# A change to a kernel

A Trainium2 kernel in raw Bass. Each change is traced through the code before it is run; then its result is given, and at the end why.

## The inputs

From the reference program:

~~~python
D_MODEL = 1024
BATCH = 1
SEQ = 256
DEPTH = 2
HEAD_DIM = 64
EPS = 1e-6
MLA_HEADS = 8
MLA_NOPE = 64
MLA_ROPE = 32
MLA_V = 64
Q_LORA = 384
KV_LORA = 256
ROPE_THETA = 10000.0
Q_BLOCK = 128
DIL_HEADS = 8
DIL_PATTERNS = ((128, 1), (512, 4), (2048, 16))
DIL_BLOCK = max(w // d for (w, d) in DIL_PATTERNS)
MOBA_HEADS = 16
MOBA_BLOCK = 256
MOBA_TOPK = 3
MOBA_QCHUNK = 16
D_FF = 4 * D_MODEL
PLE_DIM = 256
N_EVEN = (DEPTH + 1) // 2
N_ODD = DEPTH // 2
EVEN_IN = Q_LORA + KV_LORA + MLA_ROPE + 3 * DIL_HEADS * HEAD_DIM
EVEN_MIX = MLA_HEADS * MLA_V + DIL_HEADS * HEAD_DIM
ODD_MIX = MOBA_HEADS * HEAD_DIM
GRID_W = 64
CTX_LEN = 256
CONV_W = 1024
CONV_K = 3
N_HEADS = 8
N_KV_HEADS = 2
HEAD_DIM_2 = 128
GROUP = N_HEADS // N_KV_HEADS
ROPE_AXIS_DIM = HEAD_DIM_2 // 2
ROPE_PAIRS = ROPE_AXIS_DIM // 2
ATTN_SCALE = HEAD_DIM_2 ** -0.5
GLA_HEADS = 4
GLA_DK = D_MODEL // 2
GLA_DV = D_MODEL
GLA_DKH = GLA_DK // GLA_HEADS
GLA_DVH = GLA_DV // GLA_HEADS
GLA_RANK = 16
def setup_inputs(seed=0):
    out = dict(first_inputs(seed))
    for name, value in second_inputs(seed + 1).items():
        if name != "x":
            out[name + "_2"] = value
    return out
def setup_inputs(seed=0):
    import zlib
    import numpy as np
    out = dict(_drawn_inputs(seed))
    spreads = {}
    factors = {'e_cq_norm': 8.0,
     'e_ckv_norm': 5.026,
     'e_qn_nope': 8.0,
     'e_qn_rope': 8.0,
     'e_kn_nope': 8.0,
     'e_kn_rope': 8.0,
     'e_dil_qn': 5.114,
     'e_dil_kn': 5.759,
     'o_qn': 7.651,
     'o_kn': 5.922,
     'ple_norm': 6.004,
     'g_pre_2': 3.747,
     'g_post_2': 7.265,
     'q_norm_g_2': 200.0,
     'k_norm_g_2': 200.0,
     'b_decay_fwd_2': 64.0,
     'b_decay_bwd_2': 64.0,
     'gla_norm_g_2': 200.0,
     'b_gate_2': 8.0}
    for name, (base, spread) in spreads.items():
        noise = np.random.default_rng([zlib.crc32(name.encode()), seed]).standard_normal(out[name].shape)
        drawn = base * np.exp(spread * noise) if base else spread * noise
        out[name] = jnp.asarray(drawn.astype(out[name].dtype))
    for name, factor in factors.items():
        out[name] = (out[name] * factor).astype(out[name].dtype)
    return out
~~~

## The kernel

This version passes the check below. Parts that the changes do not touch are left out, as marked.

~~~python
from contextlib import ExitStack
import concourse.bass as bass
from concourse import mybir
F32 = mybir.dt.float32
F32R = mybir.dt.float32r
I32 = mybir.dt.int32
ALU = mybir.AluOpType
ACT = mybir.ActivationFunctionType
AX = mybir.AxisListType.X
P = 128
D = 1024
KC = D // P
S = 256
# ... lines 14 to 79 left out
    for layer in range(2):
# ... lines 81 to 97 left out
GH, GDK, GDV, RANK = 4, 128, 256, 16
# ... lines 99 to 123 left out
    for layer in range(2):
# ... lines 125 to 141 left out
def mixer_kernel(nc, io, out):
    plan = weight_plan(io) + second_plan(io)
    quads = [(name, sizes(q)) for name, _, qs in plan for q in qs]
    with ExitStack() as ctx:
# ... lines 146 to 159 left out
        bank = [ctx.enter_context(nc.psum_tensor(f"bank{b}", [P, BLK], F32)) for b in range(8)]
# ... lines 161 to 330 left out
        g_min, g_abs, g_normed, piece_out, z_out = (sem(n) for n in ("g_min", "g_abs", "g_normed", "piece_out", "z_out"))
        g_outer, g_state, g_att, g_out, g_rows, g_turned = (sem(n) for n in ("g_outer", "g_state", "g_att", "g_out", "g_rows", "g_turned"))
# ... lines 333 to 430 left out
        def _(act):
# ... lines 432 to 639 left out
            for layer in range(2):
# ... lines 641 to 695 left out
                def gla_level(i, n):
                    half, m = LEVELS[n], tq // (2 * LEVELS[n])
                    act.wait_ge(g_apart, T.next(g_apart))
                    act.wait_ge(g_level, (layer * GH + i) * (1 + len(LEVELS)) + n)
                    q, key = (P2D[:, n % 2, k, 0:tq].rearrange("p (m e x) -> p e m x", e=2, x=half) for k in range(2))
                    nc.scalar.activation(q, apart(APART, 0, (TOK + half, 2), (2 * half, m), (1, half)), ACT.Exp)
                    nc.scalar.activation(key[:, 0, :, :], apart(APART, TOK, (2 * half, m), (1, half)), ACT.Exp, scale=-1.0)
                    nc.scalar.activation(key[:, 1, :, :], apart(APART, half, (2 * half, m), (1, half)), ACT.Exp, scale=-1.0).then_inc(g_decay, 1)
                def gla_squares(i):
                    act.wait_ge(g_out, layer * GH + i + 1)
                    for t in range(nq):
                        last = nc.scalar.activation(ON[:, t, :], bank[6 + t // 2][:, t % 2 * GDV:(t % 2 + 1) * GDV], ACT.Square, scale=GDV ** -0.5,
                                                    accum_out=GS[:, t:t + 1])
                    last.then_inc(g_squared, 1)
                def gla_gains(i):
                    for c in range(2):
                        act.wait_ge(g_turned, (layer * GH + i) * 2 + c + 1)
                        last = nc.scalar.activation(VG[:, 0:nq, bass.ds(i * GDV + c * P, P)], bank[6 + c][:, 0:tq].rearrange("p (t n) -> p t n", t=nq),
                                                    ACT.Copy, scale=col("gla_norm_g_2", layer * 2 + c))
                    last.then_inc(g_normed, 1)
                def gla_last(i):
                    act.wait_ge(g_level, (layer * GH + i) * (1 + len(LEVELS)) + len(LEVELS) - 1)
                    exps(LASTE[:, 0:tq], bank[0][:, 0:tq])
                pieces = [n for n, _ in quads].index(f"gh{layer}")
                steps0 = T.now(gemm_step)
                def taken(q, u):
                    act.wait_ge(gemm_step, steps0 + q * SLOTS + u + 1)
                    b = bank[2 + u % 2]
                    if u == 3 or q == GH:
                        src, dst, scale = b[:, 0:tq], ZRAW[q if q < GH else GH + u][:, 0:tq], 1.0
                    elif u == 0:
                        src, dst, scale = b[:, 0:tq], GQ[:, q * TOK:q * TOK + tq], GDK ** -0.5
                    else:
                        src, dst, scale = b[:, :].rearrange("p (t n) -> p t n", t=2), VG[:, 2 * u - 2:2 * u, q * GDV:(q + 1) * GDV], 1.0
                    nc.scalar.activation(dst, src, ACT.Copy, scale=scale).then_inc(piece_out, 1)
                def next_hi(q, *slots):
                    for slot in slots:
                        act.wait_ge(gemm_step, steps0 + q * SLOTS + (3 if slot in (1, 2) and q < GH else slot + 1))
                        hi_unit(slot, *order[pieces + q + 1][slot])
                gla_abs(6)
                gla_logs()
                taken(0, 0)
                next_hi(0, 0)
                taken(0, 1)
                gla_tiles(0, 1, 2, 3)
                gla_pair(0, 0, 0, 1)
                gla_turned()
                taken(0, 2)
                next_hi(0, 1, 2)
                gla_pair(0, 0, 2, 3)
                for i in range(GH - 1):
                    if i:
                        gla_gains(i - 1)
                    taken(i, 3)
                    next_hi(i, 3)
                    gla_abs()
                    gla_level(i, 2)
                    gla_level(i, 3)
                    gla_logs()
                    taken(i + 1, 0)
                    next_hi(i + 1, 0)
                    gla_pair(i, 2, 0, 1, 2, 3)
                    taken(i + 1, 1)
                    gla_last(i)
                    gla_tiles(0, 1, 2, 3)
                    gla_squares(i)
                    gla_pair(i + 1, 0, 0, 1)
                    gla_turned()
                    gla_pair(i + 1, 0, 2, 3)
                    taken(i + 1, 2)
                    next_hi(i + 1, 1, 2)
                gla_gains(GH - 2)
                taken(GH - 1, 3)
                next_hi(GH - 1, 3)
                gla_level(GH - 1, 2)
                gla_level(GH - 1, 3)
                taken(GH, 0)
                next_hi(GH, 0)
                gla_pair(GH - 1, 2, 0, 1, 2, 3)
# ... lines 775 to 788 stand in the diff
                    nc.scalar.activation(SIGZ[:, z * TOK:z * TOK + tq], ZRAW[z][:, 0:tq], ACT.Sigmoid).then_inc(sig_done, 1)
                def sigmoid_g(b, rooms=G):
                    def work(j, base):
                        if j == 1 and b == 2:
                            act.wait_ge(z_read, layer + 1)
                        if j < 2 and b == 1:
                            act.wait_ge(bt_ready, layer * 10 + 3 + j)
                        if j < 2:
                            for c in range(4):
                                act.wait_ge(gemm_step, base + 4 * (SLOTS - 1) + c + 1)
                                nc.scalar.activation(rooms[j][:, c, 0:tq], bank[c][:, 0:tq], ACT.Sigmoid,
                                                     bias=col("b_gate_2", (layer * 3 + b) * KC + j * 4 + c)).then_inc(bank_free[c], 1)
                        if j == 1 and b == 1 and layer == 0:
                            act.wait_ge(inputs_ready, 2)
                            load_decay(1)
                            act.dma_start(MASK, io["mask"]).then_inc(mask_in, 16)
                    return work
                segment(f"mgc{layer}", [4] * 4, sigmoid_g(2, GC))
                def square_heads(room, count, w):
                    def work(j, base):
                        block = j
                        for c in range(count):
                            act.wait_ge(gemm_step, base + count * (SLOTS - 1) + c + 1)
                            nc.scalar.activation(room[:, bass.ds(block * 4 * TOK + c * TOK, w)], bank[c][:, 0:w], ACT.Square).then_inc(a_sq, 1)
                    return work
                segment(f"k{layer}", [AKV], square_heads(SQK, AKV, TOK))
                segment(f"q{layer}", [4, 4], square_heads(SQQ, 4, tq))
                segment(f"v{layer}", [4])
                def exps_of(r):
                    act.wait_ge(a_max, T.next(a_max))
                    for t in range(nq):
                        dst, src = (PL[:, r, t, :], bank[3 * r + t][:, :]) if t < NT else \
                            (PC[:, r, t - NT, :], bank[3 * r + 2][:, (t - NT) * S:(t - NT + 1) * S])
                        last = nc.scalar.activation(dst, src, ACT.Exp, bias=NM[:, r, t:t + 1], scale=SCL[:, r, t:t + 1],
                                                    accum_out=DN[:, r, t:t + 1])
                    last.then_inc(a_exp, 1)
                def turned_out(r):
                    act.wait_ge(a_turned, T.next(a_turned))
                    for t in range(NT):
                        last = nc.scalar.activation(PLT[:, r, :, t * P:(t + 1) * P],
                                                    bank[3 * r + t][:, :].rearrange("p (s n) -> p s n", s=TT), ACT.Copy)
                    if nq > NT:
                        last = nc.scalar.activation(PCT[:, r, :, :].rearrange("p s (t n) -> p s t n", t=NT),
                                                    bank[3 * r + 2][:, :].rearrange("p (t s n) -> p s t n", t=NT, s=NT), ACT.Copy)
                    last.then_inc(a_pt, 1)
                pieces_a = [n for n, _ in quads].index(f"za{layer}")
                steps1 = T.now(gemm_step)
                def gate_taken(u):
                    act.wait_ge(gemm_step, steps1 + u + 1)
                    nc.scalar.activation(ZA[u][:, 0:tq], bank[7][:, 0:tq], ACT.Copy).then_inc(z_out, 1)
                    hi_unit(u % SLOTS, *order[pieces_a + u // SLOTS + 1][u % SLOTS])
                gate_taken(0)
                for n in range(AH + 1):
                    if n:
                        turned_out((n - 1) % 2)
                    if n < AH:
                        exps_of(n % 2)
                    for u in GATE_DONE[n]:
                        gate_taken(u)
                T.next(gemm_step, 2 * SLOTS)
                act.drain()
                for u in range(KC):
                    nc.scalar.activation(SIGA[u // 4][:, u % 4, 0:tq], ZA[u][:, 0:tq], ACT.Sigmoid).then_inc(sig_done, 1)
                segment(f"mgb{layer}", [4] * 4, sigmoid_g(1, GA))
                def conv_z(j, base):
                    if j == 3:
                        sigmoid_z(SIGC, 1)(j, base)
# ... lines 856 to 894 left out
        def _(dve):
# ... lines 896 to 1263 left out
            def x_scale(v):
                dve.wait_ge(x_ss, T.next(x_ss))
                V.tensor_scalar(XSS[:, v, :], XSS[:, v, :], EPS, None, ALU.add)
                drain()
                rsqrt(XRS[:, v, :], XSS[:, v, :], nt1[:, 0:NT])
                for t in range(NT):
                    V.tensor_scalar(DIAGX[:, v, t, :], ident, XRS[:, v, t:t + 1], None, ALU.mult)
# ... lines 1271 to 1281 left out
            for layer in range(2):
# ... lines 1283 to 1294 left out
                lo(1)
                add_rows(base, 2 * SLOTS, slice(BLK, D), 2)
                lo(1)
                quad_done()
                quad_done()
                norm_split((2, 3), 0)
                def modulation(i, k, c):
                    if c == 0:
                        dve.wait_ge(ada_landed[k % ADA_BUFS], T.next(ada_landed[k % ADA_BUFS], 16))
                    n = 2 * (k % SLOTS) + c
                    w = ADA[k % ADA_BUFS][:, c * ADA_W:(c + 1) * ADA_W]
                    for v in range(2):
                        a, s = ACC[v][:, bass.ds(i * 2 * ADA_W + k // SLOTS * ADA_W, ADA_W)], CTMP[:, 2 * n + v:2 * n + v + 1]
                        last = V.tensor_scalar(a, w, s, None, ALU.mult) if n == 0 else \
                            V.scalar_tensor_tensor(a, w, s, a, ALU.mult, ALU.add)
                    if c:
                        last.then_inc(ada_used, 1)
                    drain()
                def relu_squares(j):
                    for c in range(4):
                        dve.wait_ge(bank_free[c], T.next(bank_free[c]) + 1)
                        V.tensor_tensor(SQU[:, c % 2, :], RELU[:, c, :], RELU[:, c, :], ALU.mult)
                        drain()
                        dve.wait_ge(hid_ready, T.next(hid_ready))
                        V.tensor_tensor(ATL[:, 4 * j + c, S:2 * S], SQU[:, c % 2, :], ATH[:, 4 * j + c, S:2 * S], ALU.subtract) \
                            .then_inc(u_ready, 1)
                def add_hidden(b):
                    for t in range(NT):
                        dve.wait_ge(acc_open, T.next(acc_open))
                        V.scalar_tensor_tensor(h[:, t, b * BLK:(b + 1) * BLK], bank[4 + 2 * b + t][:, :], RS2[:, t:t + 1],
                                               h[:, t, b * BLK:(b + 1) * BLK], ALU.mult, ALU.add)
                    drain().then_inc(h_ready, 1)
                for i in range(FF_STEPS):
                    parts = iter([(k, c) for k in range(8) for c in range(2)])
                    def part():
                        modulation(i, *next(parts))
                    lo(SLOTS - 1, part)
                    relu_squares(0)
                    if i == 0:
                        norm_scale(1)
                        V.tensor_tensor(RS2, RSH[:, 2:4], RSH[:, 2:4], ALU.mult)
                    lo(1, part)
                    lo(SLOTS - 1, part)
                    relu_squares(1)
                    lo(1, part)
                    lo(SLOTS, part)
                    if i < FF_STEPS - 1:
                        lo(SLOTS, part)
                    else:
                        add_hidden(0)
                        lo(2, part)
                        norm_split((0, 1), 0)
                        lo(1, part)
                        part()
                        drain().then_inc(ada_acc, 1)
                        add_hidden(1)
                        lo(1)
                    T.next(gemm_step, SLOTS * 12)
                base = T.now(gemm_step)
                rows_out(lambda t: PROJ[:, t, 0:BLK], base, 2, 0)
                lo(2)
                rows_out(lambda t: PROJ[:, t, BLK:D], base, SLOTS, 2)
                norm_split((2, 3), 0)
                norm_scale(2)
                V.tensor_copy(RS2, RSH[:, 2:4]).then_inc(rs_ready, 1)
                lo(2)
# ... lines 1361 to 1367 stand in the diff
                V.tensor_tensor(MOD[:, layer, 0:late, :], MOD[:, layer, 0:late, :], b_ada[:, 0:late, :].to_broadcast([P, late, 2]), ALU.add)
                V.tensor_tensor(MOD[:, layer, late:3 * KC, :], bank[0][:, 0:2 * MOD_STEP].rearrange("p (c v) -> p c v", v=2),
                                b_ada[:, late:3 * KC, :].to_broadcast([P, MOD_STEP, 2]), ALU.add).then_inc(bank_free[0], 1)
                T.next(bank_free[0])
                drain()
                mod = MOD[:, layer, :, :]
                for v in range(2):
                    g0, g1 = (COL[:, COLS[n][0] + layer * KC:COLS[n][0] + (layer + 1) * KC] for n in ("g_pre_2", "g_post_2"))
# ... lines 1376 to 1381 stand in the diff
                    if b and layer:
                        lo(1)
                        x_split(1)
                        lo(1)
                    else:
                        lo(SLOTS - 2 - layer)
                        if b:
                            norm_split((0, 1), S)
                    lo(1)
                    for t in range(NT):
                        n = 2 * (1 - b) + t
                        dve.wait_ge(bank_free[n], T.next(bank_free[n]) + 1)
                        g, a = GATE[:, t, b * BLK:(b + 1) * BLK], h[:, t, b * BLK:(b + 1) * BLK]
                        V.tensor_tensor(g, g, PROJ[:, t, b * BLK:(b + 1) * BLK], ALU.mult)
                        drain()
                        V.tensor_tensor(a, a, g, ALU.add)
                    drain().then_inc(h_ready, 1)
                    lo(1)
                    quad_done()
            x_scale(0)
            drain().then_inc(x_diag, 1)
            def split(dst, val, done):
                hi, lo = dst
                drain()
                V.tensor_copy(hi, val)
                drain()
                return V.tensor_tensor(lo, val, hi, ALU.subtract).then_inc(done, 1)
            def groups(n, body, count=4, per=None):
                base = T.now(gemm_step)
                lo(SLOTS - 1)
                for c in range(count):
                    dve.wait_ge(gemm_step, base + count * (SLOTS - 1) + c + 1)
                    body(n, c)
                lo(1)
                T.next(gemm_step, SLOTS * count)
            def group_blocks(n, body):
                for i in range(n):
                    groups(i, body)
            def freed(ins, c):
                ins.then_inc(bank_free[c], 1)
                T.next(bank_free[c])
            for layer in range(2):
                tq = TOK if layer == 0 else S
                nq = tq // P
                sides = ((0, slice(0, S)), (1, slice(S, TOK)))
                x_split(0)
                V.memset(RA[2 * RANK:2 * RANK + 1, :], 1.0)
                groups(0, lambda n, c: freed(V.tensor_copy(GK[:, c * TOK:(c + 1) * TOK], bank[XBANKS[1][c]][:, :]), XBANKS[1][c]))
                groups(0, lambda n, c: freed(V.tensor_copy(RA[0:2 * RANK, :], bank[c][0:2 * RANK, :]), c), 1)
                def gate_block(i, room, times):
                    def silu(n, c):
                        dve.wait_ge(sig_done, T.next(sig_done))
                        z = room[:, bass.ds(n * 4 * TOK + c * TOK, tq)] if n is not None else room[:, c * TOK:c * TOK + tq]
                        freed(V.tensor_tensor(z, z, bank[c][:, 0:tq], ALU.mult), c)
                    whole = room[:, 0:4 * TOK] if room is SIGC else room[:, bass.ds(i * 4 * TOK, 4 * TOK)]
                    groups(None if room is SIGC else i, silu)
                    drain()
                    w = whole.rearrange("p (c n) -> p c n", c=4)[:, :, 0:tq]
                    times(w)
                    split((BTH[:, bass.ds(i * 4, 4), 0:tq], BTL[:, bass.ds(i * 4, 4), 0:tq]), w, bt_ready)
                    drain()
                dve.wait_ge(mask_in, 16 * (layer + 1))
                drain()
                nb = tq // S
                orders = [TILES[d] for d in range(2)]
                def gla_min(b0=2):
                    dve.wait_ge(g_pre, T.next(g_pre))
                    V.tensor_scalar(P1[:, 1, 1, :], bank[b0 + 1][:, :], 0.0, None, ALU.min).then_inc(g_min, 1)
                    dve.wait_ge(g_abs, T.next(g_abs, 2) - 1)
                    V.tensor_scalar(P1[:, 1, 0, :], bank[b0][:, :], 0.0, None, ALU.min).then_inc(g_min, 1)
                def gla_decays(i):
                    hi, lo_ = LAS[i % 2][:, 0, :, :, :], LAS[i % 2][:, 1, :, :, :]
                    la = LOGS.rearrange("p d (t n) -> p d t n", t=TT)
                    drain()
                    dve.wait_ge(g_logs, T.next(g_logs))
                    V.tensor_tensor(LOGS, P1[:, 1, :, :], LOGS, ALU.subtract)
                    drain()
                    V.tensor_copy(hi, la)
                    drain()
                    V.tensor_tensor(lo_, la, hi, ALU.subtract).then_inc(g_la, 1)
                def gla_keys(i):
                    dve.wait_ge(g_exp, T.next(g_exp, 4))
                    key = GK[:, bass.ds(i * TOK, TOK)].rearrange("p (o n) -> p o n", o=1).to_broadcast([P, 2, TOK])
                    V.tensor_tensor(LOGS, LOGS, key, ALU.mult).then_inc(g_keys, 1)
                def gla_apart(n):
                    half = LEVELS[n]
                    m = tq // (2 * half)
                    whole, middle = ((TOK, 2), (2 * half, m), (1, 2 * half)), ((TOK - 1, 2), (2 * half, m), (0, 2 * half))
                    V.tensor_tensor(apart(APART, 0, *whole), apart(SUMS, 0, *whole), apart(SUMS, half, *middle), ALU.subtract).then_inc(g_apart, 1)
                def gla_level(n, i):
                    q, key = (a[:, bass.ds(i * TOK, tq)] for a in (GQ, GK))
                    if n == 0:
                        dve.wait_ge(piece_out, (layer * (GH + 1) + i) * SLOTS + 1)
                    if n == len(LEVELS) - 1:
                        dve.wait_ge(g_exp, T.next(g_exp))
                        for d in range(2):
                            o, x = (a.rearrange("p (t x two) -> p t x two", t=nq, two=2)[:, :, :, 1 - d] for a in (LAST[:, 0:tq], q))
                            e = LASTE[:, 0:tq].rearrange("p (t d x) -> p t d x", t=nq, d=2)[:, :, d, :]
                            last = V.scalar_tensor_tensor(o, e, 0.5, x, ALU.mult, ALU.mult)
                        last.then_inc(g_pair, 1)
                        return
                    if n // 2 == 1:
                        dve.wait_ge(g_decay, T.next(g_decay))
                        if n == 2:
                            gla_apart(3)
                        for k, x in ((0, q), (1, key)):
                            e = P2D[:, n % 2, k, 0:tq]
                            last = V.tensor_tensor(e, e, x, ALU.mult)
                        last.then_inc(g_pair, 1)
                        return
                    if n % 2 == 0:
                        dve.wait_ge(g_exp, T.next(g_exp, nq))
                    for k, x in ((0, q), (1, key)):
                        e = P2[:, n % 2, 0:nq, k, :]
                        last = V.tensor_tensor(e, e, x.rearrange("p (t n) -> p t n", n=P), ALU.mult)
                    last.then_inc(g_pair, 1)
                def gla_place(m):
                    drain()
                    dve.wait_ge(g_level, T.next(g_level))
                    V.memset(TMPA, 0.0)
                    mask = MASK[:, m * P:(m + 1) * P].rearrange("p (o n) -> p o n", o=1).to_broadcast([P, nq, P])
                    V.copy_predicated(ATT[:, 0:tq].rearrange("p (t n) -> p t n", t=nq), mask,
                                      bank[4 + m % 2][:, 0:tq].rearrange("p (t n) -> p t n", t=nq)).then_inc(g_att, 1)
                def gla_states():
                    dve.wait_ge(g_outer, T.next(g_outer))
                    V.tensor_copy(STATE[:, :, 0, :], bank[4][:, :].rearrange("p (d v) -> p d v", d=2)).then_inc(g_state, 1)
                    drain()
                    dve.wait_ge(g_qb, T.next(g_qb))
                    dve.wait_ge(g_outer, T.next(g_outer))
                    for d, o in enumerate(orders):
                        last = V.scalar_tensor_tensor(STATE[:, d, 1, :], STATE[:, d, 0, :], EBL[:, d, o[1]:o[1] + 1], bank[5][:, d * GDV:(d + 1) * GDV], ALU.mult, ALU.add)
                    last.then_inc(g_state, 1)
                    drain()
                    dve.wait_ge(g_outer, T.next(g_outer))
                    for d, o in enumerate(orders):
                        last = V.scalar_tensor_tensor(STATE[:, d, 2, :], STATE[:, d, 1, :], EBL[:, d, o[2]:o[2] + 1],
                                                      bank[2][:, d * GDV:(d + 1) * GDV], ALU.mult, ALU.add)
                    last.then_inc(g_state, 1)
                def gla_roots():
                    dve.wait_ge(g_squared, T.next(g_squared))
                    V.tensor_scalar(GS[:, 0:nq], GS[:, 0:nq], EPS, None, ALU.add)
                    drain()
                    rsqrt(GR[:, 0:nq], GS[:, 0:nq], GT[:, 0:nq])
                def gla_rows():
                    o = [bank[6 + t // 2][:, t % 2 * GDV:(t % 2 + 1) * GDV] for t in range(nq)]
                    for t in range(nq):
# ... lines 1528 to 1535 stand in the diff
                gla_apart(2)
# ... lines 1537 to 1544 stand in the diff
                    gla_level(3, i)
                    gla_place(3)
                    gla_place(4)
                    gla_decays(i + 1)
                    lo(1)
# ... lines 1550 to 1557 stand in the diff
                    gla_rows()
                    gla_level(0, i + 1)
                    gla_level(1, i + 1)
                    gla_apart(2)
                    lo(2)
                gla_states()
                lo(1)
                gla_place(0)
                gla_place(1)
                gla_place(2)
                gla_level(2, GH - 1)
                gla_level(3, GH - 1)
                gla_place(3)
                gla_place(4)
                gla_level(4, GH - 1)
# ... lines 1573 to 1580 stand in the diff
                gla_rows()
                lo(2)
                T.next(gemm_step, (GH + 1) * SLOTS)
                def gla_times(i, w):
                    o = VG[:, 0:nq, bass.ds(i * 4 * P, 4 * P)]
                    for c in range(4):
                        V.tensor_tensor(w[:, c, :].rearrange("p (t n) -> p t n", n=P), w[:, c, :].rearrange("p (t n) -> p t n", n=P),
                                        o[:, :, c * P:(c + 1) * P], ALU.mult)
                def gate_z(i):
                    w = SIGZ[:, i * 4 * TOK:(i + 1) * 4 * TOK].rearrange("p (c n) -> p c n", c=4)[:, :, 0:tq]
                    for c in range(4):
                        dve.wait_ge(sig_done, T.next(sig_done))
                        last = V.tensor_tensor(w[:, c, :], w[:, c, :], ZRAW[4 * i + c][:, 0:tq], ALU.mult)
                        if i == 1 and c == 3:
                            last.then_inc(z_read, 1)
                        if c % 2:
                            lo(1)
                    drain()
                    if i == 0:
                        dve.wait_ge(g_normed, (layer + 1) * GH)
                    gla_times(i, w)
                    lo(1)
                    split((BTH[:, 4 * i:4 * i + 4, 0:tq], BTL[:, 4 * i:4 * i + 4, 0:tq]), w, bt_ready)
                    lo(1)
                    drain()
                def gate_a(i):
                    w = SIGA[i][:, :, 0:tq]
                    for c in range(4):
                        dve.wait_ge(sig_done, T.next(sig_done))
                        V.tensor_tensor(w[:, c, :], w[:, c, :], ZA[4 * i + c][:, 0:tq], ALU.mult)
                    drain()
                    V.tensor_tensor(w, w, QG[:, i * 4 * TOK:(i + 1) * 4 * TOK].rearrange("p (c n) -> p c n", c=4)[:, :, 0:tq], ALU.mult)
                    lo(1)
                    split((BTH[:, 4 * i:4 * i + 4, 0:tq], BTL[:, 4 * i:4 * i + 4, 0:tq]), w, bt_ready)
                    lo(SLOTS - 1)
                    if layer == 0 and i == 0:
                        V.memset(WD, 0.0).then_inc(inputs_ready, 1)
                    drain()
                def gated(first, then=lambda n: None, rooms=G, gate=None):
                    def branch(n, c):
                        dve.wait_ge(bank_free[c], T.now(bank_free[c]) + 1)
                        y, o, g = Y[:, n * 4 + c, 0:tq], bank[c][:, 0:tq], rooms[n][:, c, 0:tq]
                        if first:
                            freed(V.tensor_tensor(y, g, o, ALU.mult), c)
                        else:
                            freed(V.tensor_tensor(WG[:, 0:tq], g, o, ALU.mult), c)
                            drain()
                            V.tensor_tensor(y, y, WG[:, 0:tq], ALU.add)
                            drain()
                    for n in range(2):
                        for c in range(4):
                            T.next(bank_free[c])
                        T.next(gemm_step, 4 * SLOTS)
                        if gate:
                            gate(n)
                        else:
                            lo(SLOTS)
                    for n in range(2):
                        groups(n, branch)
                        then(n)
                    drain()
                gated(True, rooms=GC, gate=gate_z)
                def head_in(dst, c, w):
                    dve.wait_ge(a_sq, T.next(a_sq))
                    freed(V.tensor_copy(dst, bank[c][:, 0:w]), c)
                def gain(hd):
# ... lines 1647 to 1806 left out
                if layer == 0:
# ... lines 1808 to 1811 left out
                    x_scale(1)
# ... lines 1813 to 1822 left out
                    x_scale(0)
# ... lines 1824 to 1830 left out
        def _(pe):
# ... lines 1832 to 2161 left out
            for layer in range(2):
# ... lines 2163 to 2171 left out
                def outside(q, u):
                    return piece_out, (layer * (GH + 1) + q) * SLOTS + u + 1
                def columns(q, u, half):
                    if half == 0:
                        unit(u)
                        if q or u >= 2:
                            pe.wait_ge(*(outside(q, u - 2) if u >= 2 else outside(q - 1, u + 2)))
# ... lines 2179 to 2183 left out
                def value_tile(q, t):
                    if t == 0:
                        unit(1)
                        unit(2)
                        if q:
                            pe.wait_ge(*outside(q - 1, 3))
                    if t == 2:
                        pe.wait_ge(*outside(q, 0))
# ... lines 2192 to 2200 left out
                def gla_pre(i, b0=2):
                    for d in range(2):
                        for t in range(TT):
                            last = mm(bank[b0 + d][:, t * P:(t + 1) * P], RA[:, t * P:(t + 1) * P], WD[:, d, bass.ds(i * GDK, GDK)], start=True, stop=True)
                    last.then_inc(g_pre, 1)
# ... lines 2206 to 2249 left out
                            key, q = K2X[:, tk], LAST[:, tk]
                        elif n // 2 == 1:
                            key, q = P2D[:, n % 2, 1, tk], P2D[:, n % 2, 0, tk]
                        else:
                            key, q = P2[:, n % 2, t, 1, :], P2[:, n % 2, t, 0, :]
                        last = mm(bank[4 + m % 2][:, tk], key, q, start=True, stop=True)
                    last.then_inc(g_level, 1)
                def gla_turn():
                    pe.wait_ge(g_keys, T.next(g_keys))
                    for d in range(2):
                        for t in range(TT):
                            last = turn(bank[4 + d][:, t * P:(t + 1) * P], P1[:, 0, d, t * P:(t + 1) * P], ident)
                    last.then_inc(g_kturned, 1)
                o = [bank[6 + t // 2][:, t % 2 * GDV:(t % 2 + 1) * GDV] for t in range(nq)]
                def values(i):
                    return [VG[:, t, bass.ds(i * GDV, GDV)] for t in range(TT)]
                def gla_outer(i):
                    v = values(i)
                    pe.wait_ge(g_kready, T.next(g_kready))
                    pe.wait_ge(*outside(i, 2))
                    for n in range(TT - 1):
                        for d in range(2):
                            t, room = TILES[d][n], bank[(4, 5, 2)[n]][:, d * GDV:(d + 1) * GDV]
                            last = mm(room, P1[:, 0, d, t * P:(t + 1) * P], v[t], start=True, stop=True)
                        last.then_inc(g_outer, 1)
                def gla_inter(i):
                    pe.wait_ge(g_qb, T.next(g_qb))
                    if i:
                        pe.wait_ge(g_normed, T.next(g_normed))
                    opened = set()
                    for n in range(1, TT):
                        pe.wait_ge(g_state, T.next(g_state))
                        for d in range(2):
                            t = TILES[d][n]
                            if t < nq:
                                mm(o[t], P1[:, 1, d, t * P:(t + 1) * P], STATE[:, d, n - 1, :], start=t // 2 not in opened, stop=False, skip_group_check=True)
                                opened.add(t // 2)
                def gla_values(i):
                    v = values(i)
                    pe.wait_ge(g_att, (layer * GH + i + 1) * (1 + len(LEVELS)))
                    for t in range(nq):
                        last = mm(o[t], ATT[:, t * P:(t + 1) * P], v[t], start=False, stop=True, skip_group_check=True)
                    last.then_inc(g_out, 1)
                def gla_rows():
                    pe.wait_ge(g_rows, T.next(g_rows))
                    for c in range(2):
                        for t in range(nq):
                            last = turn(bank[6 + c][:, t * P:(t + 1) * P], ON[:, t, c * P:(c + 1) * P], ident)
                        last.then_inc(g_turned, 1)
                for b in (2, 3):
                    pe.wait_ge(bank_free[b], T.now(bank_free[b]) + 1)
                columns(0, 0, 0)
                for b in bank_free:
                    pe.wait_ge(b, T.now(b) + 1)
                gla_pre(0, 6)
                columns(0, 0, 1)
                value_tile(0, 0)
                value_tile(0, 1)
                value_tile(0, 2)
                pe.wait_ge(g_la, T.next(g_la))
                gla_tiles(0, 0, 1)
                value_tile(0, 3)
                gla_tiles(0, 2, 3)
                gla_pair(0, 0, 0, 1)
                gla_turn()
                gla_pair(0, 0, 2, 3)
                columns(0, 3, 0)
                for i in range(GH - 1):
# ... lines 2318 to 2326 stand in the diff
                    pe.wait_ge(g_abs, 2 * (layer * GH + i + 2))
                    columns(i + 1, 0, 0)
                    columns(i + 1, 0, 1)
                    gla_scores(3, i)
                    gla_pair(i, 2, 0, 1)
                    gla_scores(4, i)
                    value_tile(i + 1, 0)
                    gla_pair(i, 2, 2, 3)
                    value_tile(i + 1, 1)
                    gla_scores(5, i)
                    gla_last(i)
                    gla_scores(6, i)
                    pe.wait_ge(g_la, T.next(g_la))
                    gla_tiles(i + 1, 0, 1)
                    gla_scores(7, i)
                    gla_tiles(i + 1, 2, 3)
                    gla_values(i)
                    gla_pair(i + 1, 0, 0, 1)
                    gla_turn()
                    value_tile(i + 1, 2)
                    gla_pair(i + 1, 0, 2, 3)
                    value_tile(i + 1, 3)
                    gla_rows()
                    columns(i + 1, 3, 0)
                i = GH - 1
                gla_outer(i)
                columns(i, 3, 1)
                gla_inter(i)
                gla_scores(0, i)
                gla_scores(1, i)
                gla_scores(2, i)
                columns(GH, 0, 0)
                columns(GH, 0, 1)
                gla_scores(3, i)
                gla_pair(i, 2, 0, 1)
                gla_scores(4, i)
                columns(GH, 1, 0)
                gla_pair(i, 2, 2, 3)
                columns(GH, 1, 1)
                gla_scores(5, i)
                gla_last(i)
                gla_scores(6, i)
                columns(GH, 2, 0)
                gla_scores(7, i)
                columns(GH, 2, 1)
                gla_values(i)
                columns(GH, 3, 0)
                columns(GH, 3, 1)
                T.next(g_normed)
                pe.wait_ge(*outside(GH, 3))
                def branch_ready():
                    first = T.next(bt_ready)
                    second = T.next(bt_ready)
                    return [(bt_ready, first)] * 2 + [(bt_ready, second)] * 2
                def gated(b, after={}):
                    for n in range(2):
                        cols_product(4, AT, tq, after={} if n else after)
                    for n in range(2):
                        cols_product(4, BT, tq, ready=b)
                gated(branch_ready(), {0: gla_rows})
                one_col = cst("ones")[:, 0:1]
                def rotated(o, q):
                    pe.wait_ge(a_gain, T.next(a_gain))
                    mm(o, cst("rot"), q, start=True, stop=True).then_inc(a_rot, 1)
                def key_sums():
                    pe.wait_ge(a_sq, T.next(a_sq, AKV))
                    for n in range(AKV * TT):
# ... lines 2394 to 2580 left out
~~~

## The check

Each version is built for the chip and then run in the instruction-level simulator with its race detector on. The run must end, and the outputs must be finite and agree with the reference within bounds. A version can fail by a data race, a semaphore race, a deadlock, NaN or inf, wrong values, a read of memory that it has not written, or a refusal by the build. The simulator fills memory that was never written with NaN and refuses most reads of bytes that still belong to an earlier tile.

## Change 1, to the kernel above

~~~diff
--- before.py
+++ after.py
@@ -775,14 +775,15 @@
                 taken(GH, 1)
                 next_hi(GH, 1)
                 gla_last(GH - 1)
-                for u in (2, 3):
-                    taken(GH, u)
-                    next_hi(GH, u)
+                taken(GH, 2)
+                next_hi(GH, 2)
+                gla_squares(GH - 1)
+                taken(GH, 3)
+                next_hi(GH, 3)
                 T.next(gemm_step, (GH + 1) * SLOTS)
                 if layer == 0:
                     act.wait_ge(g_decay, GH * 2)
                     act.dma_start(CTX, io["ctx_2"][0].rearrange("(t p) n -> p t n", p=P)).then_inc(ctx_in, 16)
-                gla_squares(GH - 1)
                 gla_gains(GH - 1)
                 act.drain()
                 for z in range(KC):
@@ -1361,7 +1362,6 @@
                 quad_done()
                 if layer:
                     lo(1)
-                    x_scale(1)
                 dve.wait_ge(ada_sums, T.next(ada_sums))
                 b_ada = COL[:, COLS["b_ada_2"][0] + layer * 3 * KC:COLS["b_ada_2"][0] + (layer + 1) * 3 * KC].rearrange("p (c o) -> p c o", o=1)
                 late = (FF_STEPS - 1) * MOD_STEP
@@ -1376,6 +1376,7 @@
                     V.scalar_tensor_tensor(mod[:, KC:2 * KC, v], mod[:, KC:2 * KC, v], 1.0, g0, ALU.add, ALU.mult)
                     V.tensor_tensor(mod[:, 2 * KC:3 * KC, v], mod[:, 2 * KC:3 * KC, v], g1, ALU.mult)
                 if layer:
+                    x_scale(1)
                     drain().then_inc(x_diag, 1)
                     V.memset(WD, 0.0).then_inc(inputs_ready, 1)
                 for b in range(2):
@@ -1528,8 +1529,8 @@
                         last = V.tensor_scalar(ON[:, t, :], o[t], GR[:, t:t + 1], None, ALU.mult)
                     last.then_inc(g_rows, 1)
                 gla_min(6)
+                gla_decays(0)
                 lo(1)
-                gla_decays(0)
                 gla_keys(0)
                 gla_level(0, 0)
                 gla_level(1, 0)
@@ -1537,8 +1538,11 @@
                 for i in range(GH - 1):
                     gla_states()
                     lo(1 if i else 3)
-                    gla_min()
+                    if layer == 0:
+                        gla_min()
                     gla_place(0)
+                    if layer:
+                        gla_min()
                     gla_place(1)
                     gla_place(2)
                     gla_level(2, i)
@@ -1550,8 +1554,8 @@
                     gla_level(4, i)
                     gla_level(5, i)
                     gla_place(5)
+                    gla_level(6, i)
                     gla_place(6)
-                    gla_level(6, i)
                     gla_place(7)
                     gla_keys(i + 1)
                     gla_roots()
@@ -1573,8 +1577,8 @@
                 gla_level(5, GH - 1)
                 lo(1)
                 gla_place(5)
+                gla_level(6, GH - 1)
                 gla_place(6)
-                gla_level(6, GH - 1)
                 gla_place(7)
                 lo(1)
                 gla_roots()
@@ -2318,9 +2322,13 @@
                     gla_outer(i)
                     columns(i, 3, 1)
                     gla_inter(i)
-                    pe.wait_ge(*outside(i, 3))
-                    gla_pre(i + 1)
+                    if layer == 0:
+                        pe.wait_ge(*outside(i, 3))
+                        gla_pre(i + 1)
                     gla_scores(0, i)
+                    if layer:
+                        pe.wait_ge(*outside(i, 3))
+                        gla_pre(i + 1)
                     gla_scores(1, i)
                     gla_scores(2, i)
                     pe.wait_ge(g_min, 2 * (layer * GH + i + 2))
~~~

### Trace

1. The hunks in order.
   - ACT: `gla_squares(GH - 1)` moves between `next_hi(GH, 2)` and `taken(GH, 3)`. It touches banks 6/7, ON, GS, `g_out` and `g_squared`.
   - DVE: in layer 1 `x_scale(1)` moves behind the `ada_sums` wait and the MOD arithmetic. It touches XSS, XRS, DIAGX, nt1, `x_ss` and `x_diag`.
   - DVE: `gla_decays(0)` moves ahead of one `lo(1)`. It touches LOGS, LAS[0], `g_logs` and `g_la`.
   - DVE: in layer 1 `gla_min()` comes after `gla_place(0)`. It touches banks 2/3, P1[:,1], `g_pre`, `g_abs` and `g_min`.
   - DVE, twice: `gla_level(6, ...)` comes before `gla_place(6)`. It touches LASTE, LAST, GQ, `g_exp` and `g_pair`.
   - PE: in layer 1 the `outside(i, 3)` wait and `gla_pre(i + 1)` come after `gla_scores(0, i)`. They touch banks 2/3 and 4.

2. Can the moved squares hang? `act.wait_ge(g_out, layer * GH + i + 1)` needs 4 in layer 0 and 8 in layer 1. PE raises it in `gla_values(3)`, after `columns(GH, 2, 1)` and before `columns(GH, 3, 0)`. ACT has passed `taken(GH, 2)`, which needs only slot 2's gemm_step, so PE reaches `gla_values` without `taken(GH, 3)`. `columns(GH, 2, 0)` needs `outside(GH, 0)`, already given.

3. `gla_values(3)` also needs g_att at 8*(layer*4+4), so DVE must reach `gla_place(7)`. Counting the DVE lo units gives 1 at the start, 3+1+2 for head 0, 1+1+2 for each of heads 1 and 2, and 1+1+1+2 for the last: 20, which is 5 quads of 4. Before `gla_place(7)` only 17 are taken, and unit 18 (before `gla_roots`) is slot 1 of the last quad. ACT issued `next_hi(GH, 1)` earlier. The final `lo(2)` wants slots 2 and 3, and stands after `gla_rows()`. `gla_roots` needs `g_squared`, which ACT now gives before slot 3. No cycle forms.

4. Are the squares' memories free? They read banks 6/7 after `g_out`, while PE goes on to `columns(GH, 3, ..)`, whose result `taken` reads from `bank[2 + u % 2]`, bank 3. ON was last read by PE's `gla_rows` of head 2, ahead of `gla_values(3)` in PE order; the Trainium skill states that matmuls complete in program order. DVE overwrites ON only after `g_squared`. The piece_out order stays 2 then 3, and the CTX load now starts later than before. This place holds.

5. Does the later `x_scale(1)` lose a drain? It begins with a wait on `x_ss`, adds EPS, drains, takes rsqrt and writes DIAGX. `drain().then_inc(x_diag, 1)` still follows and covers both DIAGX and the mod writes. The order of the `x_ss` calls is kept: v=1, then later v=0. Could `ada_sums` depend on `x_diag`? That increment already stood after the `ada_sums` wait. Could the x_ss producer need something from DVE in between? DVE now releases bank_free[0] sooner, so it withholds less. The producer is in left-out lines.

6. `gla_decays(0)` before `lo(1)`: it waits on `g_logs`. ACT runs `gla_abs(6)` and `gla_logs()` before `taken(0, 0)` and `next_hi(0, 0)`, so the logs do not hang on that lo unit. PE's `gla_pre(0, 6)` follows `columns(0, 0, 0)`, whose weights belong to the preceding quad's lo work. The leading `drain()` in `gla_decays` orders the P1 writes of `gla_min(6)`. `gla_keys(0)` waits for four `g_exp`, so the intervening lo changes nothing for LOGS.

7. Layer 1, PE and DVE, head 0: PE runs outer, `columns(0, 3, 1)`, inter, scores(0), waits piece 3, pre(1), scores(1), scores(2), then waits `g_min` and `g_abs` at 2*(4+0+2)=12. DVE runs states, lo(3), place(0), min, place(1). place(0) needs only scores(0), which now precedes pre on PE. Then min waits `g_pre`. ACT runs taken(0,3), next_hi, abs (needs `g_pre`), then level 2. Both sides move together, so no cross wait closes. Had only one side moved, pre before place would still work; here the orders match. For i=2 the target is 16, reached by the fourth min and abs of the layer.

8. Does the later pre or min collide? pre writes banks 2/3. Bank 2's third outer product is read in `gla_states`, and `gla_inter` waits all three `g_state`. Bank 3's piece is covered by the kept `outside(i, 3)` wait. scores(0) writes bank 4, read last by the first `gla_states` copy, before `g_state`. min writes P1[:,1], read by `gla_inter`, which precedes pre on PE, and `g_pre` orders it. In layer 0 both sides keep the former order.

9. ACT `gla_level(i, 2)` waits g_level for two scores and `gla_level(i, 3)` for three. scores(2) needs bank 4 emptied by place(0), which DVE does first. DVE waits `g_decay` only after place(2), and ACT reaches it after abs, which has its `g_min` by then.

10. `gla_level(6)` before `gla_place(6)`: does it wait on something place(6) gives? It waits one `g_exp` from ACT's `gla_last`, which needs g_level at base+6, so scores 0 to 5. PE's `gla_last` follows scores(5) and precedes scores(6). scores(5) writes bank 5, and its bank was emptied by place(3). Nothing needs place(6). The `T.next(g_exp)` order is unchanged, since place takes no `g_exp`.

11. LAST may be overwritten too early? Its reader, scores(7) of the former head, completed before that head's `gla_place(7)` passed g_level. `g_pair` for level 5 still comes before that for level 6 on the same engine, so scores(6) is met by the right increment. One hazard would be LAST sharing bytes with P2[:,1], which scores(6) may still read, or with TMPA, which place(6) now clears after LAST is written. The allocations are in left-out lines; nothing printed shows such sharing. The next op is place's `drain()`, so LAST is flushed.

12. For the last head the same swap stands behind `lo(1)`. ACT's `gla_last(GH - 1)` comes after next_hi(GH, 1), which needs gemm step 2 of the last piece: PE's `columns(GH, 1, 1)`, before scores(5). This needs no place(6) either.

13. No fault follows from the printed lines. The riskiest new access is the early write of LAST, ordered against its previous reader by `dve.wait_ge(g_level, T.next(g_level))` in the former place(7); the unseen aliasing remains as residue. The paired layer-1 move of pre and min is closed by `g_pre` and by the kept `outside(i, 3)` wait. The forecast is that this version will pass.

Verdict before the run: it passes the check (chance of passing: 82 in 100).

### Result

The version passed the check.

## Why change 1 passed

A near version failed with a data race:

~~~text
PsumBankConflict: PSUM bank conflict (core 0): PE WRITE(bank2) and the earlier DVE READ(bank2) both use PSUM bank 2, partitions 0-31, and nothing orders them: the earlier instruction is DVE instruction #2080 and engine PE is only synchronized with DVE instructions through #2070.
[cut]
~~~

From that version to this one:

~~~diff
--- before.py
+++ after.py
@@ -1539,6 +1539,9 @@
                     gla_states()
                     lo(1 if i else 3)
-                    gla_min()
+                    if layer == 0:
+                        gla_min()
                     gla_place(0)
+                    if layer:
+                        gla_min()
                     gla_place(1)
                     gla_place(2)
@@ -2319,7 +2322,4 @@
                     gla_outer(i)
                     columns(i, 3, 1)
-                    if layer:
-                        pe.wait_ge(*outside(i, 3))
-                        gla_pre(i + 1)
                     gla_inter(i)
                     if layer == 0:
@@ -2327,4 +2327,7 @@
                         gla_pre(i + 1)
                     gla_scores(0, i)
+                    if layer:
+                        pe.wait_ge(*outside(i, 3))
+                        gla_pre(i + 1)
                     gla_scores(1, i)
                     gla_scores(2, i)
~~~

The tightest place is bank 2 in layer 1. `gla_outer` puts its third product there (`bank[(4, 5, 2)[n]]`), and DVE reads it only in the last update of `gla_states`, which writes `STATE[:, d, 2, :]` and then raises `g_state`. `gla_pre(i + 1)` writes banks 2 and 3.

In the passing version it stands after `gla_inter(i)`, whose `pe.wait_ge(g_state, T.next(g_state))` runs three times, once for each update. PE has thus waited for that read before it overwrites the bank.

The near version called `gla_pre(i + 1)` before `gla_inter(i)` in layer 1. Its only added wait was `outside(i, 3)`, an ACT increment on `piece_out` that says nothing of DVE's read. The message fits: PE writes bank 2, DVE instruction #2080 read it, and PE is synchronized with DVE only through #2070. It does not name the source lines; #2080 is likely that last state update. The deciding rule, that two engines on one bank and quadrant must be ordered, comes from the message and from the Trainium skill's PSUM page.

The matching shift of `gla_min()` behind `gla_place(0)` closes no cycle: `gla_scores(0, i)` precedes `gla_pre` on PE, and `gla_min` waits for `g_pre`.

On a chip. No chip run of this version is shown, and a pass in the simulator leaves that open.

The trace in hindsight. The forecast was right. Step 8 decided it: bank 2's third outer product is read in `gla_states`, and `gla_inter` waits for all three `g_state`. Recounted: 20 lo units with 17 before `gla_place(7)`, targets 12 and 16, and `g_out` 4 and 8 all hold. Step 13 gave the closing lines as `g_pre` and `outside(i, 3)` and ranked the early write of LAST first, leaving out the `g_state` waits. Steps 5, 6, 9 and 11 leaned on left-out lines: the `x_ss` producer, the lo work, `gla_abs`, and the allocation of LAST. The pass settles those doubts for the simulator only.

To carry over. When a PE write into a reused PSUM bank moves past a block of matmuls, check which waits in that block cover the last read of the bank by another engine; a wait on a different engine's semaphore that says nothing of that read, such as `piece_out` here, does not replace them.
